# A change to a kernel

A Trainium2 kernel in Tile. Each change is traced through the code before it is run; then its result is given, and at the end why.

## The inputs

From the reference program:

~~~python
D_MODEL = 1024
BATCH = 1
SEQ = 512
DEPTH = 1
PLE_DIM = 256
MOBA_HEADS = 8
MOBA_HEAD_DIM = D_MODEL // 16
MOBA_WIDTH = MOBA_HEADS * MOBA_HEAD_DIM
MOBA_BLOCK = 256
MOBA_TOPK = 3
MOBA_Q_CHUNK = 64
RET_HEADS = 4
RET_HEAD_DIM = D_MODEL // 8
RET_WIDTH = RET_HEADS * RET_HEAD_DIM
RET_CHUNK = 256
MIX_WIDTH = MOBA_WIDTH + RET_WIDTH
IN_PROJ_WIDTH = 3 * MOBA_WIDTH + 4 * RET_WIDTH
SEQ_PAD_MULTIPLE = 256
D_FF = 2816
CONV_WIDTH = 3
RMS_EPS = 1e-6
GN_EPS = 1e-5
kernel_name = "hymba_moba_retnet_convffn_ple"
_drawn_inputs = setup_inputs
def setup_inputs(seed: int = 0) -> dict:
    key = jax.random.key(seed)
    ks = jax.random.split(key, 17)
    f32 = jnp.float32
    def nrm(k, shape, scale):
        return jax.random.normal(k, shape, f32) * scale
    def gain(k, shape):
        return 1.0 + 0.02 * jax.random.normal(k, shape, f32)
    return {
        "x": nrm(ks[0], (BATCH, SEQ, D_MODEL), 1.0),
        "p": nrm(ks[1], (DEPTH, BATCH, SEQ, PLE_DIM), 1.0),
        "attn_norm": gain(ks[2], (DEPTH, D_MODEL)),
        "w_in": nrm(ks[3], (DEPTH, D_MODEL, IN_PROJ_WIDTH), D_MODEL ** -0.5),
        "ret_norm": gain(ks[4], (DEPTH, RET_WIDTH)),
        "w_out": nrm(ks[5], (DEPTH, MIX_WIDTH, D_MODEL), MIX_WIDTH ** -0.5),
        "ffn_norm": gain(ks[6], (DEPTH, D_MODEL)),
        "w_up": nrm(ks[7], (DEPTH, D_MODEL, D_FF), D_MODEL ** -0.5),
        "w_gate": nrm(ks[8], (DEPTH, D_MODEL, D_FF), D_MODEL ** -0.5),
        "conv_w": nrm(ks[9], (DEPTH, CONV_WIDTH, D_FF), CONV_WIDTH ** -0.5),
        "conv_b": nrm(ks[10], (DEPTH, D_FF), 0.01),
        "w_down": nrm(ks[11], (DEPTH, D_FF, D_MODEL), D_FF ** -0.5),
        "ple_norm": gain(ks[12], (DEPTH, D_MODEL)),
        "w_ple": nrm(ks[13], (DEPTH, PLE_DIM, D_MODEL), PLE_DIM ** -0.5),
        "w_ple_gate": nrm(ks[14], (DEPTH, D_MODEL, D_MODEL), D_MODEL ** -0.5),
        "final_norm": gain(ks[15], (D_MODEL,)),
    }
def setup_inputs(seed=0):
    import zlib
    import numpy as np
    out = dict(_drawn_inputs(seed))
    spreads = {}
    factors = {'attn_norm': 3.098,
     'ret_norm': 7.192,
     'ffn_norm': 10.718,
     'conv_b': 31.787,
     'ple_norm': 200.0,
     'final_norm': 23.374,
     'p': 6.569,
     'w_ple': 6.536,
     'w_ple_gate': 8.0}
    for name, (base, spread) in spreads.items():
        noise = np.random.default_rng([zlib.crc32(name.encode()), seed]).standard_normal(out[name].shape)
        drawn = base * np.exp(spread * noise) if base else spread * noise
        out[name] = __import__('jax').numpy.asarray(drawn.astype(out[name].dtype))
    for name, factor in factors.items():
        out[name] = (out[name] * factor).astype(out[name].dtype)
    return out
~~~

## The kernel

This version passes the check below.

~~~python
from contextlib import ExitStack
import numpy as np
import concourse.bass as bass
import concourse.tile as tile
from concourse import mybir
from concourse.masks import make_identity
from concourse._compat import with_exitstack
F32 = mybir.dt.float32
F32R = mybir.dt.float32r
I32 = mybir.dt.int32
AF = mybir.ActivationFunctionType
ALU = mybir.AluOpType
AX = mybir.AxisListType
P = 128
T = 512
D = 1024
NT = T // P
ND = D // P
HM = 8
DH = 64
MW = HM * DH
HR = 4
DR = 128
RW = HR * DR
F = 2816
NF = F // P
PLE = 256
RMS_EPS = 1e-6
GN_EPS = 1e-5
NEG = -3.0e38
HEAP = 80
V_FFN, V_PLE, V_RET, V_CW, V_CB, V_ROWS = 0, 8, 16, 20, 86, 108
@with_exitstack
def hybrid_layer_kernel(ctx, tc, x, p, attn_norm, w_in, ret_norm, w_out, ffn_norm, w_up, w_gate,
                        conv_w, conv_b, w_down, ple_norm, w_ple, w_ple_gate, final_norm, decay, out):
    nc = tc.nc
    x, p, w_in, w_out, w_up, w_gate, w_down, w_ple, w_ple_gate = (
        x[0], p[0, 0], w_in[0], w_out[0], w_up[0], w_gate[0], w_down[0], w_ple[0], w_ple_gate[0])
    out = out[0]
    const = ctx.enter_context(tc.tile_pool(name="const", bufs=1))
    heap = ctx.enter_context(tc.tile_pool(name="heap", bufs=HEAP))
    wpool = ctx.enter_context(tc.tile_pool(name="wpool", bufs=1))
    small = ctx.enter_context(tc.tile_pool(name="small", bufs=4))
    psum = ctx.enter_context(tc.tile_pool(name="psum", bufs=8, space=bass.MemoryType.PSUM))
    n_of = {}
    def nm(s):
        n_of[s] = n_of.get(s, 0) + 1
        return f"{s}_{n_of[s]}"
    def h2k(s, dt=F32):
        return heap.tile([P, T], dt, tag="b2k", name=nm(s))
    def ps(s):
        return psum.tile([P, T], F32, tag="ps", name=nm(s))
    def sm(s, n=4, dt=F32):
        return small.tile([P, n], dt, tag=f"sm{n}", name=nm(s), bufs=12)
    def f(a):
        return a.bitcast(F32)
    def hi_of(src, s, scale=None):
        hi = h2k(s + "h", F32R)
        nc.scalar.activation(hi, src, AF.Copy, scale=1.0 if scale is None else scale)
        return hi
    def split(src, s):
        hi = hi_of(src, s)
        lo = h2k(s + "l", F32R)
        nc.vector.tensor_tensor(lo, src, f(hi), op=ALU.subtract)
        return hi, lo
    def split_scaled(src, g, s):
        hi = hi_of(src, s, scale=g)
        lo = h2k(s + "l", F32R)
        nc.vector.scalar_tensor_tensor(lo, src, g, f(hi), op0=ALU.mult, op1=ALU.subtract)
        return hi, lo
    def mm3(acc, a, b, first, last):
        nc.tensor.matmul(acc, a[0], b[0], start=first, stop=False)
        nc.tensor.matmul(acc, a[0], b[1], start=False, stop=False)
        nc.tensor.matmul(acc, a[1], b[0], start=False, stop=last)
    jobs, parts, ready, pindex = [], [], {}, {}
    def add_job(load, shape, keys, heaped=False):
        jobs.append([load, shape, None])
        for i, key in enumerate(keys):
            pindex[key] = len(parts)
            parts.append((key, len(jobs) - 1, i, heaped))
    def w_cols(keys, src, k0, nk, c0s, per=P):
        def load(raw):
            if all(b - a == per for a, b in zip(c0s, c0s[1:])):
                runs = [(0, len(c0s))]
            else:
                runs = [(j, 1) for j in range(len(c0s))]
            for j, n in runs:
                nc.sync.dma_start(raw[:, :, j * per:(j + n) * per],
                                  src[k0 * P:(k0 + nk) * P, c0s[j]:c0s[j] + n * per].rearrange("(k p) c -> p k c", p=P))
        add_job(load, (nk, len(c0s) * per, per), keys)
    def w_rows(keys, src, k0, c0, heaped=False):
        def load(raw):
            nc.sync.dma_start(raw, src[k0 * P:(k0 + 4) * P, c0:c0 + T].rearrange("(k p) c -> p k c", p=P))
        add_job(load, (4, T, 0), keys, heaped)
    issued, halved = [0], [0]
    def fetch(upto):
        while issued[0] < min(upto, len(jobs)):
            load, (nk, cols, _), _ = job = jobs[issued[0]]
            raw = wpool.tile([P, 2048], F32, tag="wr", name=nm("wr"), bufs=2)[:, :nk * cols]
            raw = raw.rearrange("p (k c) -> p k c", k=nk)
            load(raw)
            job[2] = raw
            issued[0] += 1
    def last_of(engine):
        return next(i for i in reversed(nc.cur_bb.bb.instructions) if i.engine == engine)
    def prepare(upto):
        while halved[0] < min(upto, len(parts)):
            key, j, i, heaped = parts[halved[0]]
            final = halved[0] + 1 == len(parts) or parts[halved[0] + 1][1] != j
            fetch(j + 2 if final else j + 1)
            (nk, cols, per), raw = jobs[j][1:]
            if heaped:
                ready[key] = split(raw[:, i, :], "wg")
            else:
                part = raw[:, :, i * per:(i + 1) * per] if per else raw[:, 2 * i:2 * i + 2, :]
                n, c = part.shape[1:]
                hi, lo = (wpool.tile([P, 1024], F32R, tag=tag, name=nm(tag), bufs=3)[:, :n * c].rearrange(
                    "p (k c) -> p k c", k=n) for tag in ("wh", "wl"))
                nc.scalar.activation(hi, part, AF.Copy)
                aside = key[0] in ("mv", "rq", "rk", "rg", "mq", "mk", "out") and key not in (("mv", 0), ("mv", 1))
                (nc.gpsimd if aside else nc.vector).tensor_tensor(lo, part, f(hi), op=ALU.subtract)
                ready[key] = (hi, lo)
            halved[0] += 1
    def need(key, ahead=1):
        prepare(pindex[key] + 1 + ahead)
        return ready.pop(key)
    QK = {"mq": 0, "mk": MW, "mv": 2 * MW, "rq": 3 * MW, "rk": 3 * MW + RW, "rv": 3 * MW + 2 * RW,
          "rg": 3 * MW + 3 * RW}
    for k in range(2):
        w_rows([("mv", 2 * k), ("mv", 2 * k + 1)], w_in, 4 * k, QK["mv"])
    feature_tiles = [(n, h) for h in range(HR) for n in ("rq", "rk", "rg")]
    feature_tiles += [(n, h) for h in range(HR) for n in ("mq", "mk")]
    for i in range(0, len(feature_tiles), 2):
        two = feature_tiles[i:i + 2]
        w_cols(two, w_in, 0, ND, [QK[n] + P * h for n, h in two])
        if i >= 16:
            w_cols([("out", 1, i // 2 - 8)], w_out, 4, 4, [256 * (i // 2 - 8)], 256)
    w_cols([("out", 1, 2), ("out", 1, 3)], w_out, 4, 4, [512, 768], 256)
    for g in range(2):
        w_cols([("out", 0, 2 * g), ("out", 0, 2 * g + 1)], w_out, 0, 4, [512 * g, 512 * g + 256], 256)
    HALVES = ((0, 12), (12, 10))
    for h, (f0, nf) in enumerate(HALVES):
        for ft in range(f0, f0 + nf, 2):
            w_cols([("up", ft), ("up", ft + 1)], w_up, 0, ND, [ft * P, (ft + 1) * P])
            w_cols([("gate", ft), ("gate", ft + 1)], w_gate, 0, ND, [ft * P, (ft + 1) * P])
        for g in range(4):
            for kc in range(2):
                if h == 1 and g >= 2 and kc == 1:
                    w_rows([("pg", 0, 4 * (g - 2) + j) for j in range(4)], w_ple_gate, 4 * (g - 2), 0, True)
                w_cols([("down", h, kc, 2 * g), ("down", h, kc, 2 * g + 1)], w_down, f0 + kc * nf // 2, nf // 2,
                       [256 * g, 256 * g + P])
    for k in range(2):
        w_rows([("pg", 1, 4 * k + j) for j in range(4)], w_ple_gate, 4 * k, T, True)
    ident = const.tile([P, P], F32, name="ident")
    make_identity(nc, ident)
    xn, vraw = [], []
    grow = const.tile([ND, P], F32, name="grow")
    nc.gpsimd.dma_start(grow, attn_norm[0].rearrange("(r c) -> r c", c=P))
    for k in range(ND):
        t = h2k("xn")
        nc.sync.dma_start(t.rearrange("p (t c) -> p t c", t=NT),
                          x[:, k * P:(k + 1) * P].rearrange("(t p) c -> p t c", p=P))
        xn.append(t)
        t = h2k("vraw")
        nc.sync.dma_start(t, w_in[k * P:(k + 1) * P, QK["rv"]:QK["rv"] + RW])
        vraw.append(t)
    ones = const.tile([P, 1], F32, name="ones")
    nc.vector.memset(ones, 1.0)
    blank = h2k("blank", F32R)
    nc.vector.memset(f(blank), 0.0)
    warm = ps("warm")
    for i in range(6):
        nc.tensor.matmul(warm, blank[:, :P], blank, start=True, stop=True)
    nc.scalar.activation(blank[:, :P], f(blank[:, :P]), AF.Copy)
    vrow = const.tile([V_ROWS, P], F32, name="vrow")
    for r, a in ((V_FFN, ffn_norm), (V_PLE, ple_norm), (V_RET, ret_norm)):
        v = a[0].rearrange("(r c) -> r c", c=P)
        nc.sync.dma_start(vrow[r:r + v.shape[0], :], v)
    nc.sync.dma_start(vrow[V_CW:V_CB, :], conv_w[0].rearrange("j (r c) -> (j r) c", c=P))
    nc.sync.dma_start(vrow[V_CB:V_ROWS, :], conv_b[0].rearrange("(r c) -> r c", c=P))
    fetch(2)
    gv_ps = ps("gv")
    nc.tensor.transpose(gv_ps[:, :ND], grow, ident[:ND, :ND])
    gv = const.tile([P, ND], F32, name="gv")
    nc.vector.tensor_copy(gv, gv_ps[:, :ND])
    def rsqrt(total, n, scale, eps, s):
        v = sm(s + "v", n)
        nc.vector.tensor_scalar(v, total, scale, eps, op0=ALU.mult, op1=ALU.add)
        return rsqrt_of(v, n, s)
    def rsqrt_of(v, n, s):
        sh = sm(s + "s", n, I32)
        nc.vector.tensor_scalar(sh, v.bitcast(I32), 1, None, op0=ALU.logical_shift_right)
        half = sm(s + "f", n)
        nc.vector.tensor_scalar(half, v, -0.5, None, op0=ALU.mult)
        y0 = sm(s + "y", n, I32)
        nc.vector.tensor_scalar(y0, sh, -1.0, float(0x5F3759DF), op0=ALU.mult, op1=ALU.add)
        y = y0.bitcast(F32)
        for i in range(3):
            t = sm(s + "t", n)
            if n == 1:
                nc.vector.scalar_tensor_tensor(t, y, half, y, op0=ALU.mult, op1=ALU.mult)
            else:
                nc.vector.tensor_tensor(t, y, y, op=ALU.mult)
                nc.vector.tensor_tensor(t, t, half, op=ALU.mult)
            y2 = sm(s + "y", n)
            nc.vector.scalar_tensor_tensor(y2, t, 1.5, y, op0=ALU.add, op1=ALU.mult)
            y = y2
        return y
    def row_of(y, s):
        r = ps(s)
        for t in range(NT):
            nc.tensor.transpose(r[:, t * P:(t + 1) * P], y[:, t:t + 1].to_broadcast([P, P]), ident)
        return r
    def column_sums(sq, s):
        r = ps(s)
        for t in range(NT):
            nc.tensor.matmul(r[:, t:t + 1], sq[:, t * P:(t + 1) * P], ones, start=True, stop=True)
        return r[:, :NT]
    xT, h1 = [], []
    ss = const.tile([P, ND, NT], F32, name="ss")
    def enter(k):
        tp = ps("xt")
        for t in range(NT):
            nc.tensor.transpose(tp[:, t * P:(t + 1) * P], xn[k][:, t * P:(t + 1) * P], ident)
        wh = hi_of(vraw[k], "rvw")
        g = gv[:, k:k + 1]
        hi = hi_of(tp, "h1", scale=g)
        r = h2k("xT")
        nc.scalar.activation(r, tp, AF.Copy)
        xT.append(r)
        wl, lo = h2k("rvwl", F32R), h2k("h1l", F32R)
        nc.vector.tensor_tensor(wl, vraw[k], f(wh), op=ALU.subtract)
        nc.vector.scalar_tensor_tensor(lo, tp, g, f(hi), op0=ALU.mult, op1=ALU.subtract)
        h1.append((hi, lo))
        return wh, wl
    def sum_squares(k):
        sq = h2k("sq")
        nc.gpsimd.tensor_tensor(sq, xn[k], xn[k], op=ALU.mult)
        nc.vector.tensor_reduce(ss[:, k, :], sq.rearrange("p (t c) -> p t c", t=NT), axis=AX.X, op=ALU.add)
    def token_tile(k, t):
        return h1[k][0][:, t * P:(t + 1) * P], h1[k][1][:, t * P:(t + 1) * P]
    rv_acc = [ps("rv") for _ in range(NT)]
    w_next = enter(0)
    for k in range(ND):
        w = w_next
        if k + 1 < ND:
            w_next = enter(k + 1)
        if k + 2 == ND:
            with tc.issue_after(last_of(mybir.EngineType.Activation)), tc.issue_after(last_of(mybir.EngineType.DVE)):
                prepare(2)
        for t in range(NT):
            mm3(rv_acc[t], token_tile(k, t), w, k == 0, k == ND - 1)
        sum_squares(k)
    tot = sm("tot")
    nc.vector.tensor_reduce(tot, ss.rearrange("p k t -> p t k"), axis=AX.X, op=ALU.add)
    r1 = const.tile([P, NT], F32, name="r1")
    nc.vector.tensor_copy(r1, rsqrt(tot, NT, 1.0 / D, RMS_EPS, "r1"))
    vec_ps = ps("vec")
    nc.tensor.transpose(vec_ps[:, :V_ROWS], vrow, ident[:V_ROWS, :V_ROWS])
    vec = const.tile([P, V_ROWS], F32, name="vec")
    nc.scalar.activation(vec, vec_ps[:, :V_ROWS], AF.Copy)
    def g_of(row):
        return vec[:, row:row + 1]
    base = h2k("base")
    nc.gpsimd.iota(base, pattern=[[1, T]], base=-384, channel_multiplier=-1, allow_small_or_imprecise_dtypes=True)
    nc.gpsimd.affine_select(base, base, pattern=[[-1, T]], base=384, channel_multiplier=1,
                            compare_op=ALU.is_ge, fill=NEG)
    mv_acc = []
    rv, mv = [], []
    for kk in range(4):
        w = need(("mv", kk))
        for t in range(NT):
            if kk == 0:
                mv_acc.append(ps("mv"))
            for k in (2 * kk, 2 * kk + 1):
                mm3(mv_acc[t], token_tile(k, t), (w[0][:, k % 2, :], w[1][:, k % 2, :]), k == 0, k == ND - 1)
        a = h2k("va")
        nc.scalar.activation(a, rv_acc[kk], AF.Copy, scale=r1[:, kk:kk + 1])
        mean = sm("vm")
        nc.vector.tensor_reduce(mean, a.rearrange("p (h e) -> p h e", h=HR), axis=AX.X, op=ALU.add)
        nc.vector.tensor_scalar(mean, mean, 1.0 / DR, None, op0=ALU.mult)
        c = h2k("vc")
        for h in range(HR):
            nc.vector.tensor_scalar(c[:, h * DR:(h + 1) * DR], a[:, h * DR:(h + 1) * DR], mean[:, h:h + 1], None,
                                    op0=ALU.subtract)
        rv.append(split(c, "rv"))
        if kk == 2:
            r1p = row_of(r1, "r1p")
            r1b = h2k("r1b")
            nc.scalar.activation(r1b, r1p, AF.Copy)
    mix = [None] * ND
    HALF = (slice(0, DH), slice(DH, 2 * DH))
    qs, sil = {}, {}
    def project(name, i):
        w = need((name, i))
        acc = ps("pj")
        for k in range(ND):
            mm3(acc, (w[0][:, k, :], w[1][:, k, :]), h1[k], k == 0, k == ND - 1)
        t = h2k("pt")
        nc.vector.scalar_tensor_tensor(t, acc, DH ** -0.5 if name == "mq" else 1.0, r1b, op0=ALU.mult, op1=ALU.mult)
        if name == "rg":
            sil[i] = h2k("sil")
            nc.scalar.activation(sil[i], t, AF.Silu)
        elif name == "mq":
            two = [h2k("mq", F32R) for _ in range(2)]
            for e in range(2):
                nc.scalar.activation(two[e][HALF[e]], t[HALF[e]], AF.Copy)
                nc.vector.tensor_tensor(two[e][HALF[1 - e]], t[HALF[e]], f(two[e][HALF[e]]), op=ALU.subtract)
            qs[name, i] = two
        elif name == "mk":
            hi = hi_of(t, "mk")
            two = [h2k("mk", F32R) for _ in range(2)]
            for e in range(2):
                nc.sync.dma_start(f(two[e][HALF[1 - e]]), f(hi[HALF[e]]))
                nc.vector.tensor_tensor(two[e][HALF[e]], t[HALF[e]], f(hi[HALF[e]]), op=ALU.subtract)
            qs[name, i] = (hi, two)
        else:
            qs[name, i] = split(t, name)
    corner = []
    for i in range(3):
        corner.append([h2k("corner", F32R) for _ in range(2)])
        for t in corner[i]:
            nc.gpsimd.memset(f(t[:, 256:384] if i == 2 else t[:, :P]), 0.0)
    rs, rt, decs = {}, {}, {}
    def ret_decay(h):
        decs[h] = h2k("dec")
        nc.sync.dma_start(decs[h], decay[h])
    def ret_scores(h):
        q, k = qs.pop(("rq", h)), qs.pop(("rk", h))
        dec = decs.pop(h)
        if h + 1 < HR:
            ret_decay(h + 1)
        rs[h] = []
        for kt in range(NT):
            q0 = min(kt, 2) * P
            own = kt * P
            s = ps("rs")
            mm3(s[:, q0:], (k[0][:, own:own + P], k[1][:, own:own + P]), (q[0][:, q0:], q[1][:, q0:]), True, True)
            t = h2k("rt")
            nc.vector.tensor_tensor(t[:, own:], s[:, own:], dec[:, :T - own], op=ALU.mult)
            hi, lo = corner[2] if kt == NT - 1 else (h2k("rh", F32R), h2k("rl", F32R))
            nc.scalar.activation(hi[:, own:], t[:, own:], AF.Copy)
            nc.vector.tensor_tensor(lo[:, own:], t[:, own:], f(hi[:, own:]), op=ALU.subtract)
            rs[h].append((hi, lo))
    def ret_values(h):
        o = ps("ro")
        vc = slice(h * DR, (h + 1) * DR)
        for kt, (hi, lo) in enumerate(rs.pop(h)):
            q0 = min(kt, 2) * P
            mm3(o[:, q0:], (rv[kt][0][:, vc], rv[kt][1][:, vc]), (hi[:, q0:], lo[:, q0:]), kt == 0, kt == NT - 1)
        sq = h2k("rsq")
        nc.scalar.activation(sq, o, AF.Square)
        t1 = h2k("rt1")
        nc.vector.scalar_tensor_tensor(t1, o, g_of(V_RET + h), sil[h], op0=ALU.mult, op1=ALU.mult)
        rt[h] = sq, t1
    def ret_sums(h):
        sq, t1 = rt[h]
        rt[h] = rsqrt(column_sums(sq, "rcs"), NT, 1.0 / DR, GN_EPS, "rr"), t1
    def ret_gate(h):
        y, t1 = rt.pop(h)
        t2 = h2k("rt2")
        nc.vector.tensor_tensor(t2, row_of(y, "rrow"), t1, op=ALU.mult)
        mix[MW // P + h] = split(t2, "mx")
    biases, probs, probsT = {}, {}, {}
    def moba_bias(h):
        biases[h] = h2k("bias")
        nc.gpsimd.tensor_scalar(biases[h], base, 2.0 ** -(h + 1), None, op0=ALU.mult)
    def softmax(s, h, qt, e):
        keys = P * (qt + 1)
        least = sm("ml", 1)
        nc.vector.tensor_tensor_reduce(e, s[:, :keys], biases[h][:, T - keys:], scale=-1.0,
                                       scalar=3.4e38, op0=ALU.add, op1=ALU.min, accum_out=least)
        total = sm("mt", 1)
        nc.scalar.activation(e, e, AF.Exp, bias=least, scale=-1.0, accum_out=total)
        inv = sm("mi", 1)
        nc.vector.reciprocal(inv, total)
        nc.vector.tensor_scalar(e, e, inv, None, op0=ALU.mult)
    def moba_scores(g, b):
        q, (kh, kx) = qs["mq", g], qs["mk", g]
        pr = probs[g, b] = {}
        if b == 0:
            both = [h2k("me") for _ in range(2)]
        for qt in (2 * b, 2 * b + 1):
            keys = P * (qt + 1)
            wide = max(keys, 256)
            ss = [ps("ms") for _ in range(2)]
            own = slice(qt * P, (qt + 1) * P)
            for e in range(2):
                nc.tensor.matmul(ss[e][:, :wide], q[e][HALF[e], own], kh[HALF[e], :wide], start=True, stop=False)
            for e in range(2):
                nc.tensor.matmul(ss[e][:, :wide], q[e][:, own], kx[e][:, :wide], start=False, stop=True)
            for e in range(2):
                if b == 0:
                    pr[e, qt] = both[e][:, qt * P:qt * P + keys]
                else:
                    pr[e, qt] = h2k("me")[:, :keys]
                softmax(ss[e], 2 * g + e, qt, pr[e, qt])
        if b == 1:
            del qs["mq", g], qs["mk", g]
            for e in range(2):
                del biases[2 * g + e]
        elif g + 1 < HM // 2:
            for e in range(2):
                moba_bias(2 * g + 2 + e)
    def moba_turn(g, b):
        pr = probs.pop((g, b))
        probsT[g, b] = []
        for e in range(2):
            for kp in range(b, -1, -1):
                tp = ps("mp")
                hi, lo = corner[e] if kp == b else (h2k("mph", F32R), h2k("mpl", F32R))
                c0 = P if kp == b else 0
                for kt, c in ((2 * kp + 1, 0), (2 * kp, 256)):
                    for i in range(2):
                        qt = 2 * b + i
                        if kt <= qt:
                            nc.tensor.transpose(tp[:, c + i * P:c + (i + 1) * P], pr[e, qt][:, kt * P:(kt + 1) * P],
                                                ident)
                nc.scalar.activation(hi[:, c0:], tp[:, c0:], AF.Copy)
                nc.vector.tensor_tensor(lo[:, c0:], tp[:, c0:], f(hi[:, c0:]), op=ALU.subtract)
                probsT[g, b].append((e, kp, hi, lo))
    def moba_values(g, b):
        o = ps("mo")
        for e, kp, hi, lo in probsT.pop((g, b)):
            acc = o[:, e * 256:(e + 1) * 256]
            for kt, c in ((2 * kp + 1, 0), (2 * kp, 256)):
                v = mv[kt][g // 2][:, (2 * (g % 2) + e) * P:(2 * (g % 2) + e + 1) * P]
                nc.tensor.matmul(acc, v, hi[:, c:c + 256], start=kt == 2 * b + 1, stop=False)
                nc.tensor.matmul(acc, v, lo[:, c:c + 256], start=False, stop=kt == 0)
        if b == 0:
            mix[g] = (h2k("mxh", F32R), h2k("mxl", F32R))
        hi, lo = (m[:, b * 256:(b + 1) * 256] for m in mix[g])
        rest, t = h2k("mr"), h2k("mt")
        for e in range(2):
            acc = o[:, e * 256:(e + 1) * 256]
            nc.scalar.activation(rest[HALF[e], :256], acc[HALF[1 - e]], AF.Copy)
            nc.vector.tensor_tensor(t[HALF[e], :256], acc[HALF[e]], rest[HALF[e], :256], op=ALU.add)
        nc.scalar.activation(hi, t[:, :256], AF.Copy)
        nc.vector.tensor_tensor(lo, t[:, :256], f(hi), op=ALU.subtract)
    wout = {}
    def out_half(half, dt):
        if dt % 2 == 0:
            wout[half] = need(("out", half, dt // 2))
        w = wout[half]
        c = slice((dt % 2) * P, (dt % 2 + 1) * P)
        acc = ps("ou")
        for k in range(4):
            mm3(acc, (w[0][:, k, c], w[1][:, k, c]), mix[4 * half + k], k == 0, k == 3)
        return acc
    def out_two(dt, ks, accs=None):
        if accs is None:
            wout[dt] = need(("out", 0, dt // 2))
        accs = accs or [ps("ou") for _ in range(2)]
        for i in range(2):
            c = slice(i * P, (i + 1) * P)
            for k in ks:
                mm3(accs[i], (wout[dt][0][:, k, c], wout[dt][1][:, k, c]), mix[k], k == 0, k == 3)
        return accs
    def out_first(dt):
        acc = out_half(1, dt)
        t = h2k("x1p")
        nc.vector.tensor_tensor(t, acc, xT[dt], op=ALU.add)
        xT[dt] = t
    pT, wp, pw = [], {}, {}
    ple_in = {}
    def ple_load():
        for c in range(2):
            for k in range(2):
                t = ple_in["w", c, k] = h2k("wpr")
                nc.sync.dma_start(t, w_ple[k * P:(k + 1) * P, c * T:(c + 1) * T])
        for j in range(2):
            t = ple_in["p", j] = h2k("pn")
            nc.sync.dma_start(t.rearrange("p (t c) -> p t c", t=2),
                              p[j * 256:(j + 1) * 256, :].rearrange("(t p) c -> p t c", p=P))
    def ple_turn(j):
        tp = ps("pt")
        for t in range(NT):
            c = (t % 2) * PLE + j * P
            nc.tensor.transpose(tp[:, t * P:(t + 1) * P], ple_in["p", t // 2][:, c:c + P], ident)
        pT.append(split(tp, "pT"))
    def ple_weights(c, k):
        w = ple_in.pop(("w", c, k))
        hi = hi_of(w, "wp")
        lo = h2k("wpl", F32R)
        nc.gpsimd.tensor_tensor(lo, w, f(hi), op=ALU.subtract)
        wp[c, k] = hi, lo
    def ple_product(t, c):
        acc = ps("pw")
        for k in range(2):
            mm3(acc, (pT[k][0][:, t * P:(t + 1) * P], pT[k][1][:, t * P:(t + 1) * P]), wp[c, k], k == 0, k == 1)
        pw[t, c] = h2k("pw")
        nc.scalar.activation(pw[t, c], acc, AF.Copy)
    def moba_v(t):
        mv.append([h2k("mv", F32R) for _ in range(2)])
        for g in range(HM // 2):
            acc = mv_acc[t][:, g * P:(g + 1) * P].rearrange("p (e d) -> p e d", e=2)
            v = mv[t][g // 2][:, (g % 2) * 256:(g % 2 + 1) * 256].rearrange("p (s d) -> p s d", s=4)
            hi, lo = v[:, 0:4:3, :], v[:, 1:3, :]
            nc.scalar.activation(hi, acc, AF.Copy, scale=r1[:, t:t + 1])
            nc.vector.scalar_tensor_tensor(lo, acc, r1[:, t:t + 1], f(hi), op0=ALU.mult, op1=ALU.subtract)
    ret_decay(0)
    project("rq", 0)
    moba_v(0)
    project("rk", 0)
    moba_v(1)
    moba_v(2)
    project("rg", 0)
    tiles = feature_tiles[3:15]
    for h in range(HR):
        ret_scores(h)
        project(*tiles[3 * h])
        ret_values(h)
        if h == 0:
            moba_v(3)
        if h:
            ret_gate(h - 1)
        project(*tiles[3 * h + 1])
        ret_sums(h)
        project(*tiles[3 * h + 2])
    for h in range(2):
        moba_bias(h)
    ple_load()
    big = [lambda n=n, h=h: project(n, h) for n, h in feature_tiles[15:]]
    mid = [lambda dt=dt: out_first(dt) for dt in range(ND)]
    few = [lambda t=t, c=c: ple_product(t, c) for c in range(2) for t in range(NT)]
    fills = []
    for i in range(5):
        fills += [[big[i]], mid[i - 1:i]]
    fills += [[mid[4], few[0]], [mid[5], few[1]], [mid[6], few[2]], [mid[7], few[3]], few[4:5], few[5:6], few[6:7],
              few[7:8], [], []]
    out_accs = {}
    for i in range(HM + 2):
        if i < HM:
            moba_scores(i // 2, i % 2)
        for go in fills[2 * i]:
            go()
        if i == 0:
            ret_gate(HR - 1)
        if i == HM + 1:
            out_accs[0] = out_two(0, range(3))
        if i >= 2:
            moba_values((i - 2) // 2, i % 2)
        if 1 <= i <= HM:
            moba_turn((i - 1) // 2, (i - 1) % 2)
        for go in fills[2 * i + 1]:
            go()
        if 1 <= i < 5:
            ple_weights((i - 1) // 2, (i - 1) % 2)
        if i in (2, 3):
            ple_turn(i - 2)
    out_accs[2] = out_two(2, range(3))
    for dt in range(0, 4, 2):
        out_two(dt, [3], out_accs[dt])
    def squares(t, sums):
        sq = h2k("sq")
        nc.scalar.activation(sq, t, AF.Square)
        if sums is None:
            return sq
        s2 = h2k("sqs")
        nc.gpsimd.tensor_tensor(s2, sums, sq, op=ALU.add)
        return s2
    x1, h2, sums = [], [], None
    def next_norm(dt):
        h2.append(split_scaled(x1[dt], g_of(V_FFN + dt), "h2"))
        return squares(x1[dt], sums)
    for dt in range(ND):
        acc = out_accs[dt // 2 * 2][dt % 2] if dt < 4 else out_half(0, dt)
        t = h2k("x1")
        nc.vector.tensor_tensor(t, acc, xT[dt], op=ALU.add)
        x1.append(t)
        if dt:
            sums = next_norm(dt - 1)
    sums = next_norm(ND - 1)
    wup = {}
    def up_gate(name, ft, ks=range(ND), acc=None):
        if acc is None:
            acc = ps(name)
            wup[ft] = need((name, ft))
        w = wup[ft]
        for k in ks:
            mm3(acc, (w[0][:, k, :], w[1][:, k, :]), h2[k], k == 0, k == ND - 1)
        return acc
    def activate(ft, up, gate):
        u = wpool.tile([P, T + 2], F32, tag="u", name=nm("u"), bufs=2)
        nc.gpsimd.memset(u[:, 0:2], 0.0)
        nc.vector.tensor_tensor(u[:, 2:], up, r2b, op=ALU.mult)
        c = h2k("c")
        nc.scalar.activation(c, u[:, 2:], AF.Identity, scale=g_of(V_CW + 2 * NF + ft), bias=g_of(V_CB + ft))
        c1 = h2k("c1")
        nc.vector.scalar_tensor_tensor(c1, u[:, 1:T + 1], g_of(V_CW + NF + ft), c, op0=ALU.mult, op1=ALU.add)
        c2 = h2k("c2")
        nc.vector.scalar_tensor_tensor(c2, u[:, 0:T], g_of(V_CW + ft), c1, op0=ALU.mult, op1=ALU.add)
        ge = h2k("ge")
        nc.scalar.activation(ge, c2, AF.Gelu_apprx_tanh)
        ga = h2k("ga")
        nc.vector.tensor_tensor(ga, gate, r2b, op=ALU.mult)
        a = h2k("a")
        nc.vector.tensor_tensor(a, ge, ga, op=ALU.mult)
        return split(a, "ac")
    first_ups = [up_gate("up", i, range(ND - 1)) for i in range(2)]
    for i in range(2):
        up_gate("up", i, [ND - 1], first_ups[i])
    r2 = rsqrt(column_sums(sums, "cs2"), NT, 1.0 / D, RMS_EPS, "r2")
    first_gate = up_gate("gate", 0)
    r2p = row_of(r2, "r2p")
    r2b = h2k("r2b")
    nc.scalar.activation(r2b, r2p, AF.Copy)
    sums = None
    h3, x2 = [], x1
    for h, (f0, nf) in enumerate(HALVES):
        act = []
        for ft in range(f0, f0 + nf, 2):
            ups = first_ups if ft == 0 else [up_gate("up", ft + i) for i in range(2)]
            for i in range(2):
                act.append(activate(ft + i, ups[i], up_gate("gate", ft + i) if ft + i else first_gate))
        nk = nf // 2
        for g in range(4):
            accs = [ps("dn") for _ in range(2)]
            for kc in range(2):
                for i in range(2):
                    w = need(("down", h, kc, 2 * g + i))
                    for k in range(nk):
                        mm3(accs[i], (w[0][:, k, :], w[1][:, k, :]), act[kc * nk + k], kc == 0 and k == 0,
                            kc == 1 and k == nk - 1)
            for i in range(2):
                dt = 2 * g + i
                t = h2k("x2")
                nc.vector.tensor_tensor(t, accs[i], x1[dt], op=ALU.add)
                x1[dt] = t
            if h == 1:
                for i in range(2):
                    t = x1[2 * g + i]
                    h3.append(split_scaled(t, g_of(V_PLE + 2 * g + i), "h3"))
                    sums = squares(t, sums)
    fn = [h2k("fn") for _ in range(2)]
    with tc.issue_after(last_of(mybir.EngineType.SP)):
        for c in range(2):
            nc.sync.dma_start(fn[c], final_norm[None, c * T:(c + 1) * T].to_broadcast([P, T]))
    wg, x3, mean = {}, {}, {}
    def gate_product(t, c, lo, hi, acc=None, ks=range(ND)):
        acc = ps("pg") if acc is None else acc
        for k in ks:
            w = wg[c, k]
            mm3(acc[:, lo:hi], (h3[k][0][:, t * P:(t + 1) * P], h3[k][1][:, t * P:(t + 1) * P]),
                (w[0][:, lo:hi], w[1][:, lo:hi]), k == 0, k == ND - 1)
        return acc
    def x2_back(t, c):
        tp = ps("x2t")
        for i in range(4):
            nc.tensor.transpose(tp[:, i * P:(i + 1) * P], x2[4 * c + i][:, t * P:(t + 1) * P], ident)
        return tp
    def finish(t, c, accs, xt, cuts):
        s, m, sq = h2k("sg"), h2k("sm"), h2k("fsq")
        y = x3[t, c] = h2k("x3")
        cols = [slice(*cut) for cut in cuts]
        for acc, v in zip(accs, cols):
            nc.scalar.activation(s[:, v], acc[:, v], AF.Sigmoid, scale=r3[:, t:t + 1])
        for v in cols:
            nc.vector.tensor_tensor(m[:, v], s[:, v], pw[t, c][:, v], op=ALU.mult)
            nc.vector.tensor_tensor(y[:, v], m[:, v], xt[:, v], op=ALU.add)
            before, mean[t] = mean.get(t, RMS_EPS), sm("fm", 1)
            nc.vector.tensor_tensor_reduce(sq[:, v], y[:, v], y[:, v], scale=1.0 / D, scalar=before, op0=ALU.mult,
                                           op1=ALU.add, accum_out=mean[t])
        if len(cuts) == 1:
            yn = x3[t, c] = h2k("x3n")
            nc.gpsimd.tensor_tensor(yn, y, fn[c], op=ALU.mult)
    for k in range(ND):
        wg[0, k] = need(("pg", 0, k), 0)
    for c in range(2):
        for t in range(NT):
            if c == 0:
                for k in (2 * t, 2 * t + 1):
                    wg[1, k] = need(("pg", 1, k), 0)
            cuts = [(0, 256), (256, T)] if (t, c) == (NT - 1, 1) else [(0, T)]
            if (t, c) == (0, 0):
                early = [gate_product(i, 0, 0, T, None, range(ND - 1)) for i in range(2)]
                for i in range(2):
                    gate_product(i, 0, 0, T, early[i], [ND - 1])
                r3 = rsqrt(column_sums(sums, "cs3"), NT, 1.0 / D, RMS_EPS, "r3")
            last = (t, c) == (NT - 1, 1)
            xt = x2_back(t, c) if last else None
            if c == 0 and t < 2:
                accs = [early[t]]
            else:
                accs = [gate_product(t, c, *cut) for cut in cuts]
            xt = xt or x2_back(t, c)
            finish(t, c, accs, xt, cuts)
            if c == 0:
                continue
            o = [h2k("o") for _ in range(2)]
            r4 = rsqrt_of(mean[t], 1, "r4")
            if not last:
                for i in range(2):
                    nc.gpsimd.tensor_scalar(o[i], x3[t, i], r4, None, op0=ALU.mult)
            else:
                nc.scalar.activation(o[0], x3[t, 0], AF.Copy, scale=r4)
                for q in range(2):
                    v = slice(q * 256, (q + 1) * 256)
                    nc.vector.scalar_tensor_tensor(o[1][:, v], x3[t, 1][:, v], r4, fn[1][:, v],
                                                   op0=ALU.mult, op1=ALU.mult)
                    nc.sync.dma_start(out[t * P:(t + 1) * P, T + v.start:T + v.stop], o[1][:, v])
                nc.scalar.dma_start(out[t * P:(t + 1) * P, :T], o[0])
                break
            for i in range(2):
                nc.sync.dma_start(out[t * P:(t + 1) * P, i * T:(i + 1) * T], o[i])
    before = None
    for ins in list(nc.cur_bb.bb.instructions):
        if ins.engine != mybir.EngineType.PE:
            continue
        if before is not None:
            tc.add_manual_dep(ins, before.name, mybir.DependencyInfo(
                mybir.DependencyClass.NoSync, mybir.DependencyReason.DATA), reason="program order")
        before = ins
def decay_table():
    h = np.arange(HR, dtype=np.float64)
    lg = np.log1p(-np.exp2(-5.0 - h))
    d = np.arange(T)[None, :] - np.arange(P)[:, None]
    t = np.where(d >= 0, np.exp(lg[:, None, None] * np.maximum(d, 0)), 0.0) * DR ** -0.5
    return np.ascontiguousarray(t.astype(np.float32))
_INS = ["x", "p", "attn_norm", "w_in", "ret_norm", "w_out", "ffn_norm", "w_up", "w_gate", "conv_w", "conv_b",
        "w_down", "ple_norm", "w_ple", "w_ple_gate", "final_norm"]
def kernel(**inputs):
    import concourse.bacc as _bacc
    from concourse.bass_utils import run_bass_kernel_spmd as _run
    nc = _bacc.Bacc("TRN2", target_bir_lowering=False, num_devices=1)
    arrays, args = {}, []
    for name in _INS:
        a = np.ascontiguousarray(inputs[name])
        arrays[f"in_{name}_dram"] = a
        args.append(nc.dram_tensor(f"in_{name}_dram", a.shape, mybir.dt.from_np(a.dtype), kind="ExternalInput").ap())
    dec = decay_table()
    arrays["decay_dram"] = dec
    args.append(nc.dram_tensor("decay_dram", dec.shape, F32, kind="ExternalInput").ap())
    args.append(nc.dram_tensor("out_0_dram", (1, T, D), F32, kind="ExternalOutput").ap())
    with tile.TileContext(nc, schedule_with_timeline_sim=True) as tc:
        hybrid_layer_kernel(tc, *args)
    r = _run(nc, [arrays], core_ids=[0])
    return r.results[0]["out_0_dram"]
~~~

## The check

Each version is built for the chip and then run in the instruction-level simulator with its race detector on. The run must end, and the outputs must be finite and agree with the reference within bounds. A version can fail by a data race, a semaphore race, a deadlock, NaN or inf, wrong values, a read of memory that it has not written, or a refusal by the build. The simulator fills memory that was never written with NaN and refuses most reads of bytes that still belong to an earlier tile. Tile gives a tile its slot at its first write; tiles of one tag take their slots in the order in which the code first writes them, while other ready work may be reordered; a deadlock over slots is found when the kernel is built.

## Change 1, to the kernel above

~~~diff
--- before.py
+++ after.py
@@ -128,14 +128,12 @@
           "rg": 3 * MW + 3 * RW}
     for k in range(2):
         w_rows([("mv", 2 * k), ("mv", 2 * k + 1)], w_in, 4 * k, QK["mv"])
-    feature_tiles = [(n, h) for h in range(HR) for n in ("rq", "rk", "rg")]
-    feature_tiles += [(n, h) for h in range(HR) for n in ("mq", "mk")]
+    feature_tiles = [(n, h) for h in range(HR) for n in ("rq", "rk", "rg", "mk", "mq")]
     for i in range(0, len(feature_tiles), 2):
         two = feature_tiles[i:i + 2]
         w_cols(two, w_in, 0, ND, [QK[n] + P * h for n, h in two])
-        if i >= 16:
-            w_cols([("out", 1, i // 2 - 8)], w_out, 4, 4, [256 * (i // 2 - 8)], 256)
-    w_cols([("out", 1, 2), ("out", 1, 3)], w_out, 4, 4, [512, 768], 256)
+    for g in range(2):
+        w_cols([("out", 1, 2 * g), ("out", 1, 2 * g + 1)], w_out, 4, 4, [512 * g, 512 * g + 256], 256)
     for g in range(2):
         w_cols([("out", 0, 2 * g), ("out", 0, 2 * g + 1)], w_out, 0, 4, [512 * g, 512 * g + 256], 256)
     HALVES = ((0, 12), (12, 10))
@@ -308,12 +306,13 @@
                 nc.vector.tensor_tensor(two[e][HALF[1 - e]], t[HALF[e]], f(two[e][HALF[e]]), op=ALU.subtract)
             qs[name, i] = two
         elif name == "mk":
-            hi = hi_of(t, "mk")
-            two = [h2k("mk", F32R) for _ in range(2)]
-            for e in range(2):
-                nc.sync.dma_start(f(two[e][HALF[1 - e]]), f(hi[HALF[e]]))
-                nc.vector.tensor_tensor(two[e][HALF[e]], t[HALF[e]], f(hi[HALF[e]]), op=ALU.subtract)
-            qs[name, i] = (hi, two)
+            both = split(t, "mk")
+            two = [[h2k("mk2", F32R) for _ in range(2)] for _ in range(2)]
+            for part, tiles in zip(both, two):
+                for e in range(2):
+                    for half in HALF:
+                        nc.sync.dma_start(f(tiles[e][half]), f(part[HALF[e]]))
+            qs[name, i] = two
         else:
             qs[name, i] = split(t, name)
     corner = []
@@ -325,13 +324,15 @@
     def ret_decay(h):
         decs[h] = h2k("dec")
         nc.sync.dma_start(decs[h], decay[h])
-    def ret_scores(h):
-        q, k = qs.pop(("rq", h)), qs.pop(("rk", h))
-        dec = decs.pop(h)
-        if h + 1 < HR:
-            ret_decay(h + 1)
-        rs[h] = []
-        for kt in range(NT):
+    def ret_scores(h, kts):
+        q, k, dec = qs["rq", h], qs["rk", h], decs[h]
+        if kts[0] == 0:
+            rs[h] = []
+        else:
+            del qs["rq", h], qs["rk", h], decs[h]
+            if h + 1 < HR:
+                ret_decay(h + 1)
+        for kt in kts:
             q0 = min(kt, 2) * P
             own = kt * P
             s = ps("rs")
@@ -376,7 +377,7 @@
         nc.vector.reciprocal(inv, total)
         nc.vector.tensor_scalar(e, e, inv, None, op0=ALU.mult)
     def moba_scores(g, b):
-        q, (kh, kx) = qs["mq", g], qs["mk", g]
+        q, (kh, kl) = qs["mq", g], qs["mk", g]
         pr = probs[g, b] = {}
         if b == 0:
             both = [h2k("me") for _ in range(2)]
@@ -386,9 +387,8 @@
             ss = [ps("ms") for _ in range(2)]
             own = slice(qt * P, (qt + 1) * P)
             for e in range(2):
-                nc.tensor.matmul(ss[e][:, :wide], q[e][HALF[e], own], kh[HALF[e], :wide], start=True, stop=False)
-            for e in range(2):
-                nc.tensor.matmul(ss[e][:, :wide], q[e][:, own], kx[e][:, :wide], start=False, stop=True)
+                nc.tensor.matmul(ss[e][:, :wide], q[e][:, own], kh[e][:, :wide], start=True, stop=False)
+                nc.tensor.matmul(ss[e][:, :wide], q[e][:, own], kl[e][:, :wide], start=False, stop=True)
             for e in range(2):
                 if b == 0:
                     pr[e, qt] = both[e][:, qt * P:qt * P + keys]
@@ -499,56 +499,36 @@
             nc.scalar.activation(hi, acc, AF.Copy, scale=r1[:, t:t + 1])
             nc.vector.scalar_tensor_tensor(lo, acc, r1[:, t:t + 1], f(hi), op0=ALU.mult, op1=ALU.subtract)
     ret_decay(0)
-    project("rq", 0)
-    moba_v(0)
-    project("rk", 0)
-    moba_v(1)
-    moba_v(2)
-    project("rg", 0)
-    tiles = feature_tiles[3:15]
-    for h in range(HR):
-        ret_scores(h)
-        project(*tiles[3 * h])
-        ret_values(h)
-        if h == 0:
-            moba_v(3)
-        if h:
-            ret_gate(h - 1)
-        project(*tiles[3 * h + 1])
-        ret_sums(h)
-        project(*tiles[3 * h + 2])
     for h in range(2):
         moba_bias(h)
-    ple_load()
-    big = [lambda n=n, h=h: project(n, h) for n, h in feature_tiles[15:]]
     mid = [lambda dt=dt: out_first(dt) for dt in range(ND)]
     few = [lambda t=t, c=c: ple_product(t, c) for c in range(2) for t in range(NT)]
-    fills = []
-    for i in range(5):
-        fills += [[big[i]], mid[i - 1:i]]
-    fills += [[mid[4], few[0]], [mid[5], few[1]], [mid[6], few[2]], [mid[7], few[3]], few[4:5], few[5:6], few[6:7],
-              few[7:8], [], []]
+    ends = [few[i:i + 2] for i in range(0, 8, 2)] + [mid[i:i + 2] for i in range(0, ND, 2)]
     out_accs = {}
-    for i in range(HM + 2):
-        if i < HM:
-            moba_scores(i // 2, i % 2)
-        for go in fills[2 * i]:
-            go()
-        if i == 0:
-            ret_gate(HR - 1)
-        if i == HM + 1:
-            out_accs[0] = out_two(0, range(3))
-        if i >= 2:
-            moba_values((i - 2) // 2, i % 2)
-        if 1 <= i <= HM:
-            moba_turn((i - 1) // 2, (i - 1) % 2)
-        for go in fills[2 * i + 1]:
-            go()
-        if 1 <= i < 5:
-            ple_weights((i - 1) // 2, (i - 1) % 2)
-        if i in (2, 3):
-            ple_turn(i - 2)
-    out_accs[2] = out_two(2, range(3))
+    steps = ((2, lambda h: ret_scores(h, (0, 1))), (3, lambda h: ret_scores(h, (2, 3))), (5, ret_values),
+             (6, lambda h: moba_scores(h, 0)), (6, ret_sums), (7, lambda h: moba_scores(h, 1)), (8, ret_gate),
+             (8, lambda h: moba_turn(h, 0)), (10, lambda h: moba_turn(h, 1)), (10, lambda h: moba_values(h, 0)),
+             (12, lambda h: moba_values(h, 1)))
+    for n in range(len(feature_tiles) + 8):
+        if n < len(feature_tiles):
+            project(*feature_tiles[n])
+        else:
+            for go in ends[n - len(feature_tiles)]:
+                go()
+        if n < NT:
+            moba_v(n)
+        for late, go in steps[::-1]:
+            h, i = divmod(n - late, 5)
+            if i == 0 and 0 <= h < HR:
+                go(h)
+        if n == 9:
+            ple_load()
+        if 11 <= n < 15:
+            ple_weights((n - 11) // 2, (n - 11) % 2)
+        if 16 <= n < 18:
+            ple_turn(n - 16)
+    for dt in (0, 2):
+        out_accs[dt] = out_two(dt, range(3))
     for dt in range(0, 4, 2):
         out_two(dt, [3], out_accs[dt])
     def squares(t, sums):
~~~

### Trace

1. Hunks in diff order.
- Hunk 1: `feature_tiles` becomes head-major (rq, rk, rg, mk, mq); the `("out", 1, *)` weight jobs move after all feature jobs. Touches tags "wr", "wh", "wl".
- Hunk 2: "mk" builds four "b2k" tiles per group through eight `nc.sync.dma_start` copies.
- Hunk 3: `ret_scores` is split into kts (0,1) and (2,3).
- Hunks 4, 5: score matmuls become two full-K matmuls into `ss[e]` (tag "ps").
- Hunk 6: a new schedule over n = 0..27; touches "ps" (8 slots), "b2k" (80 slots), `corner`, `mv_acc`.

2. Weight order. Do the `need` calls follow `parts`? Features are needed at n = 0..19 in list order. n = 20..23 run `few`. n = 24..27 run `mid` pairs, and `out_half(1, dt)` needs ("out",1,0..3) in order. `out_two` then needs ("out",0,0) and ("out",0,1). Each new job is nk·cols = 4·512 = 2048, the size of "wr". The order matches.

3. Score arithmetic. `q[e]` holds hi in `HALF[e]` and lo in `HALF[1 - e]`. `kh[e]` has the hi rows `HALF[e]` copied into both halves, `kl[e]` the lo rows. The sum is (qh+ql)·kh + (qh+ql)·kl = q·k. All 128 partitions of all four tiles are written. The DMAs are `f(...)` to `f(...)`, so no cast is asked of the SP queue. The matmul pair has start then stop on one bank.

4. Schedule by hand, step at n = late + 5h, with `steps[::-1]` running later stages first.
- n=2: project rg0, `moba_v(2)`, `ret_scores(0,(0,1))`; rq0, rk0 came at n=0,1.
- n=3: mk0, `moba_v(3)`, scores (2,3). n=5: `ret_values(0)`. n=6: `ret_sums(0)`, `moba_scores(0,0)`.
- n=7: rg1, `moba_scores(0,1)`, `ret_scores(1,(0,1))`.
- n=8: mk1, `moba_turn(0,0)`, `ret_gate(0)`, `ret_scores(1,(2,3))`.
- n=10: rq2, `moba_values(0,0)`, `moba_turn(0,1)`, `ret_values(1)`.
- n=12: rg2, `moba_values(0,1)`, `moba_scores(1,1)`, `ret_scores(2,(0,1))`.
- n=13: mk2, `moba_turn(1,0)`.
- Last: `ret_gate(3)` at 23, before `out_first` at 24; `moba_values(3,1)` at 27, before `out_two`. `ple_turn` at 16, 17 and `ple_weights` at 11..14 precede `few` at 20.
Every dictionary key exists when read.

5. Is `corner` overwritten before it is read? `corner[e]` is written by `moba_turn(g,0)` at 8+5g and read by `moba_values(g,0)` at 10+5g, which the reversed list places ahead of `moba_turn(g,1)` in the same n. `moba_values(g,1)` reads at 12+5g, and the next write is at 13+5g. `corner[2]` is written at 3+5h and read at 5+5h. No write falls between a write and its reader.

6. PSUM. `mv_acc` holds 4 banks at n=0 and loses one per n through `moba_v`. At n=2, `mv_acc[3]` remains beside "pj" and two "rs". Score tiles are drained by DVE work with no later PE dependency. The end holds four "ou" banks. Eight slots suffice provided the draining ops get their heap tiles.

7. Heap, persistent tiles. Does the live count stay within `HEAP = 80`? Held from before n=0: `xT` 8, `h1` 16 (read until project mq3 at n=19), `rv` 8 (until `ret_values(3)` at 20), `r1b` 1, `base` 1 (until `moba_bias` at 16), `corner` 6, `mv` 8. That is 48. The interleaving now keeps retention and MoBA state alive together, where the old order had freed `rv` before the MoBA loop.

8. n=8 after `ret_scores(1,(2,3))`: 48 + mk1 4 + `sil[1]` 1 + biases 2 + `probs[0,1]` 4 + `mix[4]` 2 + `rs[1]` 6 + dec 1 = 68. n=9 adds mq1 2 and `ple_load` 6: 76.

9. n=10. rq2 adds 2: 78, with "pt" passing through. `moba_values(0,0)` writes `rest`, `t`, then `hi` of `mix[0]`. `rest` is released after the adds, so 78 + t + hi = 80. `lo` still reads `t` and `hi`, which would be 81. Is the count inflated? The ple tiles are first written by DMA in code order within tag "b2k", and they are read only from n=11, so all six count. Recheck of n=8: `ret_decay(2)` writes dec2, and dec1 dies; one tile. `probsT[0,0]` sits in `corner`, so it adds none. rq1, rk1 die after the scores. The sum of 68 stands as far as program order goes.

10. Can any of the 78 be released early by reordered work? Their last readers:
- `rs[1]`: matmuls of `ret_values(1)`, later on PE. PE is chained in "program order", but those matmuls wait only on earlier PE work. Ahead of them are the transposes of `moba_turn(0,1)`: four "mp" banks, which can all be filled without being drained, and these transposes release the 4 `probs[0,1]` tiles.
So step 9 is corrected: PE can run ahead, freeing 4, then `rs[1]` 6. The excess at n=10 can resolve while PSUM has room.

11. Continue with strict counts. End of n=10: 78 + `mix[0]` 2 − probs 4 + probsT 4 − `rs[1]` 6 − sil 1 + sq, t1 2 = 75. n=11: rk2 +2 = 77; `ret_sums` −1 = 76; `moba_scores(1,0)` `both` +2, new biases +2 = 80; `ple_weights(0,0)` writes hi and lo while `w` is live: hi is 81, lo 82, net 81.
What can free slots? `probsT[0,1]` 4 tiles, read by `moba_values(0,1)` matmuls at n=12, behind project rg2 on PE. That projection needs a bank and weights, no heap. So these can free, provided ACT and DVE deliver the weight halves; 77 remain.

12. n=12, from 77: "pt", `sil[2]` give 78; `rest`, `t` pass at 80. `moba_scores(1,1)` adds four "me": 79, 80, 81, 82. The softmax writes `e` while reading `biases[2]`, `biases[3]`, and both biases have their last read at qt=3. mq1, mk1 (6 tiles) are last read by the qt=3 score matmuls, which need only banks: `q[0]`, `kh[0]`, `kl[0]` and the rest free there. Count after: 82 − 6 − 2 = 74. Then `rs[2]` +4 = 78.

13. n=13, from 78: project mk2 writes "pt" 79, `both` hi 80, lo 81, with lo reading "pt" and hi. Then four "mk2" tiles need `both` live: 78 + 2 + 4 = 84. Frees by run-ahead: `moba_turn(1,0)` transposes release `both` "me" 2, giving 82 as the peak; hi dies after its two copies, so the need is 78 + lo 1 + 4 = 83, less 2 = 81. Further: `ret_gate(1)` frees t1 only through `t2`, a later heap write. `ret_scores(2,(2,3))` matmuls come next on PE and are the last readers of rq2, rk2 (4 tiles). They need "mp" 2, "rrow" 1 and "rs" 2 banks, which fit in 8. The need falls to 77 on the most favourable run-ahead.

14. n=13 end: 78 + 4 − 2 − 1 + 2 − 4 + 2 + ple net 2 = 81. n=14: mq2 +2, ple +1 = 84. Relief requires PE passing rq3 at n=15 to `probs[1,1]` transposes (−4), holding "pj" for mq2, "pj" rq3, "mo", four "mp": 7 banks, and `ret_values(2)` the eighth (−6). n=15 adds rq3 2, `mix[1]` 2, probsT 4; n=16 adds rk3, `both`, biases, `pT`. Strict counts reach about 86 at n=16 and more at n=18 with `pT` 4 and mk3.

15. Weighing. Values, order and `corner` reuse close. The heap exceeds 80 in program order from n=10, by a margin that grows with `mix` and `wp`. Each escape needs PE running ahead past projections whose weight halves sit on ACT and DVE queues and whose banks cannot drain without heap slots. The run-ahead needed lengthens toward the 8-bank limit. The forecast is a slot deadlock on "b2k", found at build.

Verdict before the run: it deadlocks (chance of passing: 22 in 100).

### Result

The version deadlocked.

~~~text
DeadlockException: Deadlock detected!
Tile u_3_3263 (needed by I-3264, InstMemset from kernel.py::565) is waiting for a slot of tag 'u' of pool 'wpool' (bufs=2); all of that tag's slots are held by u_1_3105, u_2_3153.
Tile wh_25_2226 (needed by I-2228, InstActivation from kernel.py::119) is waiting for a slot of tag 'wh' of pool 'wpool' (bufs=3); all of that tag's slots are held by wh_22_1887, wh_23_2005, wh_24_2138.
Tile mph_4_1859 (needed by I-1865, InstActivation from kernel.py::419) is waiting for a slot of tag 'b2k' of pool 'heap' (bufs=80); all of that tag's slots are held by base_1_419, bias_5_1508, bias_6_1510, corner_1_602, corner_2_603, corner_3_606, corner_4_607, corner_5_610, corner_6_611, dec_4_1715, h1h_1_147, h1h_2_162, h1h_3_192, h1h_4_222, h1h_5_252, h1h_6_282, h1h_7_312, h1h_8_342, h1l_1_152, h1l_2_167, h1l_3_197, h1l_4_227, h1l_5_257, h1l_6_287, h1l_7_317, h1l_8_347, mk2_10_1681, mk2_11_1682, mk2_12_1683, mk2_9_1680, mph_3_1844, mpl_3_1845, mq_5_1773, mq_6_1774, mv_10_750, mv_11_826, mv_ [cut]
Tile wr_15_2682 (needed by I-2683, InstDMACopy from kernel.py::88) is waiting for a slot of tag 'wr' of pool 'wpool' (bufs=2); all of that tag's slots are held by wr_13_2136, wr_14_2563.
If the tiles on a line above must be live at the same time, raise bufs= for their tag or give some of them another tag.
  line 715, in kernel: with tile.TileContext(nc, schedule_with_timeline_sim=True) as tc:
~~~

## Trying a fix

Step 14 found this: `mph_4`, written by `moba_turn(1, 1)` at n=15, finds all 80 `b2k` slots held; the holder list is cut. Retention and MoBA need nearly everything until `h1` dies at n=19, so a repair must keep PLE's early tiles out until then.

~~~diff
--- before.py
+++ after.py
@@ -522,10 +522,10 @@
             if i == 0 and 0 <= h < HR:
                 go(h)
-        if n == 9:
+        if n == 19:
             ple_load()
-        if 11 <= n < 15:
-            ple_weights((n - 11) // 2, (n - 11) % 2)
-        if 16 <= n < 18:
-            ple_turn(n - 16)
+            for i in range(4):
+                ple_weights(i // 2, i % 2)
+            for j in range(2):
+                ple_turn(j)
     for dt in (0, 2):
         out_accs[dt] = out_two(dt, range(3))
~~~

Without PLE, program order has 74 tiles after n=14, peaks at 79 in n=15 to 17 and at exactly 80 in n=18, where `ret_scores(3, (2, 3))` holds `t`, `hi` and `lo`. At n=19 `h1` returns 16 slots, so PLE ends near 71 and is ready for `few` at n=20. The risk is the missing margin at n=18, or a race the deadlock hid; the count favours a pass. Chance of passing: 84 in 100.

The patched version passed the check.

The run confirms that the patched version builds and passes in the simulator; it was not run on a chip. The pass proves neither the count of 80 at n=18 nor any margin. The patch cures the fault for the check, giving up the PLE preparation at n=9 to 17. "must keep PLE's early tiles out until then" is too strong: after n=18, 74 tiles leave room for the six of `ple_load`; untested.

## Why change 1 failed

By the rule given in the check, a tile takes its slot at its first write, and tiles of one tag are first written in code order. In straight code such as this kernel's, if code order itself never needs more than `bufs` of this tag or of any other, no cycle over slots arises; beyond it, only run-ahead can help. Before the change, `ret_values(3)` ran ahead of `ple_load` and the MoBA loop, so `rv` had been freed by then.

On a chip. The build stops while the instructions are being ordered, so no program exists and nothing reaches a chip.

The trace in hindsight. The forecast was right. Step 14 decided it, counting 84 at n=14 against 80 slots. Step 14's "about 86 at n=16" is false. On the same basis n=15 ends at 83 (84 + 2 + 2 + 4 − 4 − 6 = 82, and `rt[2]` replacing `sil[2]` adds 1), and n=16 reaches 89 with rk3 2, `both` 2, biases 2 and `pT` 2, less sq 1 and `base` 1. Step 12 leaves out `ple_weights` at n=12, so n=12 ends at 79 and the counts of step 13 are one low; the "ple net 2" of step 14 makes this up. In step 13 `hi` is read by four copies into two tiles, not by two copies. Steps 11 and 15 put the weight halves on ACT and DVE, but for the feature weights `aside` sends the `lo` subtraction to `nc.gpsimd`. Step 15's "Each escape" is too wide: the escape of step 10 passes no projection. Step 7 lists `mv` as held from before n=0, but `moba_v` writes it at n=0 to 3; the counts from n=8 on are unaffected.

Step 15 left the place open; the message settles it as n=15. Program order needs 87 there at the waiting write, since the transposes that last read `probs[1,1]` come before it in the code, and run-ahead frees 6 of `rs[2]`, which leaves 81. Step 15 looked to the 8-bank limit, which is not what stops the run-ahead: PE waits at the `column_sums` matmuls of `ret_sums(2)`, whose `rsq` comes later in the tag's order. The 84 at n=14 was itself passed by run-ahead. The patched version takes ten PLE tiles out of that 84.

To carry over. When a change interleaves phases that draw on one pool tag, count the live tiles of that tag at each first write in code order against `bufs`. Credit a release that comes after that write in code order only where its last reader can run without a tile of the same tag that is first written later, and with PSUM slots that can be free by then.
